# A change to a kernel

A Trainium2 kernel in raw Bass. Each change is traced through the code before it is run; then its result is given, and at the end why.

## The inputs

From the reference program:

~~~python
D_MODEL = 1024
BATCH = 1
SEQ = 256
DEPTH = 2
N_META = 16
D_ATTN = 512
D_REC = 512
D_MIX = D_ATTN + D_REC
ATTN_HEADS = 4
ATTN_HEAD_DIM = 64
V_HEAD_DIM = 2 * ATTN_HEAD_DIM
ROPE_DIM = ATTN_HEAD_DIM // 4
ROPE_THETA = 500000.0
REC_BLOCKS = 8
REC_BLOCK_DIM = D_REC // REC_BLOCKS
CONV_WIDTH = 4
LRU_C = 8.0
D_FF = -(-8 * D_MODEL // (3 * 256)) * 256
Q_BLOCK = 128
EPS = 1e-6
N_IN = 3 * D_ATTN + 2 * D_REC
GRID_W = 64
CTX_LEN = 256
NEG_INF = -1e30
MIX_WIDTH = D_MODEL
A_GROUPS = 4
A_CHUNK = 128
A_WIDTH = MIX_WIDTH // 2
A_GDIM = A_WIDTH // A_GROUPS
B_HEADS = 8
B_WIDTH = MIX_WIDTH - A_WIDTH
B_HDIM = B_WIDTH // B_HEADS
NA_ROWS = 8
NA_COLS = 16
NA_QCB = NA_COLS
NA_KCB = 2 * NA_COLS
C_HEADS = 16
C_KV_HEADS = 4
C_HDIM = D_MODEL // C_HEADS
C_QBLOCK = 128
ROPE_THETA_2 = 10000.0
D_FF_2 = 2816
CONV_W = 3
N_EVEN = (DEPTH + 1) // 2
N_ODD = DEPTH // 2
IN_AB = 2 * A_WIDTH + 3 * B_WIDTH
IN_C = (C_HEADS + 2 * C_KV_HEADS) * C_HDIM
_drawn_inputs = setup_inputs
def setup_inputs(seed=0):
    out = dict(first_inputs(seed))
    for name, value in second_inputs(seed + 1).items():
        if name != "x":
            out[name + "_2"] = value
    return out
def setup_inputs(seed=0):
    import zlib
    import numpy as np
    out = dict(_drawn_inputs(seed))
    spreads = {}
    factors = {'q_norm_g': 5.636,
     'k_norm_g': 4.985,
     'lambda_q2': 4.035,
     'subln_g': 3.866,
     'b_rg': 8.0,
     'b_ig': 8.0,
     'rec_norm_g': 3.589,
     'norm_ffn_g': 3.559,
     'a_b_s_2': 46.448,
     'a_v_g_2': 64.0,
     'b_rpb_2': 64.0,
     'c_q_g_2': 64.0,
     'c_k_g_2': 64.0,
     'conv_b_2': 52.867,
     'ctx_2': 3.201,
     'c_ctx_2': 3.305,
     'b_ada_2': 8.0,
     'norm_g_2': 6.278}
    for name, (base, spread) in spreads.items():
        noise = np.random.default_rng([zlib.crc32(name.encode()), seed]).standard_normal(out[name].shape)
        drawn = base * np.exp(spread * noise) if base else spread * noise
        out[name] = __import__('jax').numpy.asarray(drawn.astype(out[name].dtype))
    for name, factor in factors.items():
        out[name] = (out[name] * factor).astype(out[name].dtype)
    return out
~~~

## The kernel

This version passes the check below. Parts that the changes do not touch are left out, as marked.

~~~python
import math
from contextlib import ExitStack
import numpy as np
import concourse.bass as bass
from concourse import mybir
F32 = mybir.dt.float32
F32R = mybir.dt.float32r
ACT = mybir.ActivationFunctionType
ALU = mybir.AluOpType
AX_X = mybir.AxisListType.X
P = 128
D = 1024
KD = D // P
META = 16
SEQ = 256
CTX = 256
T1 = META + SEQ
T2 = SEQ + CTX
FF = 2816
# ... lines 20 to 25 stand in the diff
def rotation(half, width, dims):
    m = np.zeros((P, P), np.float32)
    for base in range(0, P, width):
        for d in range(half):
            m[base + half + d, base + d] = -1.0
# ... lines 31 to 42 left out
def rope_tables_second():
    t = np.arange(SEQ)
    inv = (np.float32(10000.0) ** (-np.arange(16, dtype=np.float32) / np.float32(16))).astype(np.float32)
    rows = (t // 64).astype(np.float32)[:, None] * inv
    cols = (t % 64).astype(np.float32)[:, None] * inv
# ... lines 48 to 51 left out
def constant_columns():
    ident = np.eye(P, dtype=np.float32)
    ones = np.ones((P, P), np.float32)
    bones = np.kron(np.eye(2, dtype=np.float32), np.ones((64, 64), np.float32))
    both = np.concatenate([ident, ones, bones], 1)
# ... lines 57 to 60 left out
    first = np.concatenate([c1, s1, causal, rotation(8, 64, 16)], 1)
# ... lines 62 to 64 left out
    c0 = np.clip(qc - 8, 0, 48)
# ... lines 66 to 88 left out
def program(nc, hT, ctxT, params, lamv, wgate, wsb, rpb, c_both, c_first, c_second,
            w_in1, w_out1, w_gu1, w_dn1, w_ada, w_in2, w_out2, w_qkv, w_outc, w_up2, w_dn2, out):
    ctx = ExitStack()
    with ctx:
        def sb(name, cols, dt=F32):
            return ctx.enter_context(nc.sbuf_tensor(name, [P, cols], dt))
        sems = {}
        def S(name):
            if name not in sems:
                sems[name] = ctx.enter_context(nc.semaphore(name))
            return sems[name]
        TH = T1 + CTX
# ... lines 101 to 104 left out
        WH_t = sb("WH_t", 2 * CH, F32R)
        WL_t = sb("WL_t", 2 * CH, F32R)
        Y = sb("Y", 4096)
        tmp = sb("tmp", 5200)
        cboth = sb("cboth", 384)
        cphase = sb("cphase", 2080)
        par = sb("par", NPARAM)
        small = sb("small", 64)
        ada = sb("ada", 2 * 96)
# ... lines 114 to 119 stand in the diff
        AL_t = sb("AL_t", FH * 512, F32R)
        PA = ctx.enter_context(nc.psum_tensor("PA", [P, 4, 512], F32))
        PB = ctx.enter_context(nc.psum_tensor("PB", [P, 4, 512], F32))
        def tiles(t, start, n, width):
            return t[:, start:start + n * width].rearrange("p (n w) -> p n w", w=width)
        H = tiles(H_t, 0, KD, TH)
# ... lines 126 to 133 stand in the diff
        ident, ones, bones = cboth[:, 0:128], cboth[:, 128:256], cboth[:, 256:384]
        adav = tiles(ada, 0, 48, 4)
        def pcol(name, i=0, n=1):
            c = PARAM[name][0] + i
            return par[:, c:c + n]
# ... lines 139 to 152 left out
        total = {}
        def take(key, n):
            base = total.get(key, 0)
            total[key] = base + n
# ... lines 157 to 178 stand in the diff
        H2 = H[:, :, META:TH]
        prj1 = tiles(big, 0, 20, T1)
        prj2 = tiles(big, 0, 20, 512)
        lins = []
        def linear(*a, **k):
            L = Linear(*a, **k)
            if lins:
                lins[-1].next = L
            lins.append(L)
            return L
        plan = []
        class Norm:
            def __init__(self, kind, l, T, src, groups, after):
                self.kind, self.l, self.T, self.src, self.groups, self.after = kind, l, T, src, groups, after
                n = KD * len(groups)
                self.q0 = take("n_sq", KD)
                self.r0 = take("n_rt", 1)
                self.x0 = take("n_xn", n if kind == "pre" else 0)
                self.xr0 = take("x_ready", n if kind == "pre" else 0)
# ... lines 198 to 228 stand in the diff
            else:
# ... lines 230 to 245 stand in the diff
        F0 = 1536 + 4 * T1
        glu_g = [tmp[:, F0 + j * T1:F0 + (j + 1) * T1] for j in range(2)]
        glu_p = [tmp[:, F0 + (2 + j) * T1:F0 + (3 + j) * T1] for j in range(2)]
        conv = [[tmp[:, F0 + (2 * j + x) * 512:F0 + (2 * j + x + 1) * 512] for x in range(2)] for j in range(2)]
        def tapv(l, t):
            return pcol(("fcw", l), t * 2 * FT, 2 * FT)
        def biasv(l):
            return pcol(("fcb", l), 0, 2 * FT)
# ... lines 254 to 294 left out
        raw_loaded = [S(f"raw_loaded{i}") for i in range(RAW)]
        raw_done = [S(f"raw_done{i}") for i in range(RAW)]
        def repeat(eng, n, step, body):
            groups = n // step
# ... lines 299 to 302 left out
            else:
                groups = 0
            for s in range(groups * step, n):
                body(0, s)
        def first(i, s, n):
            return isinstance(i, int) and s < n
        def before_norm(eng, idx):
# ... lines 310 to 313 left out
            if what == "linear":
                if prev.kind == "add":
                    eng.wait_ge(S("of_dve"), prev.d0 + prev.n * prev.outs)
                else:
                    eng.wait_ge(S("of_act"), prev.a0 + prev.n * prev.outs)
# ... lines 319 to 325 left out
        def _(sp):
            sp.dma_start(par[:, :], params).then_inc(S("par_loaded"), 16)
            sp.dma_start(tmp[:, 4096:4096 + LAM_COLS], lamv).then_inc(S("par_loaded"), 16)
            sp.dma_start(cboth[:, :], c_both).then_inc(S("cboth_loaded"), 16)
            sp.dma_start(H1, hT.rearrange("(k p) t -> p k t", p=P)).then_inc(S("hT_loaded"), 16)
            sp.dma_start(H2[:, :, SEQ:T2], ctxT.rearrange("(k p) t -> p k t", p=P)).then_inc(S("ctx_loaded"), 16)
            nf = c_first.shape[1]
            def load(i, s, L, which):
# ... lines 334 to 347 stand in the diff
                        for which in range(L.mul):
                            load(i, s, L, which)
                    repeat(sp, L.n, L.step, body)
                    if L is lins[0]:
                        sp.dma_start(cphase[:, 0:nf], c_first).then_inc(S("cfirst_loaded"), 16)
                        sp.dma_start(cphase[:, nf:nf + 1024], wgate).then_inc(S("cfirst_loaded"), 16)
            sp.wait_ge(S("post"), total["post"])
            sp.dma_start(out.rearrange("(k p) t -> p k t", p=P), H2[:, :, 0:SEQ]).then_inc(S("stored"), 16)
# ... lines 356 to 374 stand in the diff
                            elif L.kind in ("add", "conv"):
                                pe.wait_ge(S("of_dve"), L.d0 + o - 3 + i * (L.outs * L.step))
                            elif oo == 0:
                                pe.wait_ge(S("of_act"), L.a0 + s - 1 + i * L.step)
# ... lines 379 to 401 stand in the diff
                    pe.wait_ge(S("n_sq"), n.q0 + k + 1)
                    pe.matmul(PB[:, 0, 0:n.T], ones, sqb[k % 2][:, 0:n.T], start=(k == 0),
                              stop=(k == KD - 1)).then_inc(S("n_sum"), 1)
            def mix1_pe(pe, l):
                ps = [PB[:, :, 0:T1], PA[:, :, 0:T1]]
# ... lines 407 to 550 left out
            def mix3_pe(pe, xr0):
# ... lines 552 to 574 left out
                def scores(u):
# ... lines 576 to 578 left out
                    r = slice(64 * c, 64 * c + 64)
                    pe.matmul(PA[:, u % 2, :], prj2[r, j, b * 128:(b + 1) * 128], prj2[r, 8 + j // 4, :],
                              start=True, stop=True).then_inc(S("a3_s"), 1)
                def value(v, kb):
# ... lines 583 to 589 stand in the diff
                    linear_pe(x)
                elif what == "norm":
                    norm_pe(x)
                elif what == "mix1":
# ... lines 594 to 598 left out
        @block.vector
        def _(dve):
            count = [0]
            def link(ins):
# ... lines 603 to 663 stand in the diff
            def norm_dve(n):
                T = n.T
                dve.wait_ge(S("n_rt"), n.r0 + 1)
                link(dve.reciprocal(rt[:, 0:T], rt[:, 0:T]))
# ... lines 668 to 674 left out
                for j in range(len(items)):
                    k, g = items[j]
                    a, b = n.groups[g][:2]
                    if n.kind == "pre" and j >= 4:
                        dve.wait_ge(S("x_ready"), n.xr0 + j - 3)
# ... lines 680 to 693 left out
            def low(n, items, xnv, j):
                k, g = items[j]
                a, b, _, shift = n.groups[g]
                dve.wait_ge(S("n_hi"), n.x0 + j + 1)
                if shift is None:
                    dve.tensor_tensor(XL[:, k, a:b], xnv(j), XHf[:, k, a:b], ALU.subtract).then_inc(S("x_ready"), 1)
                else:
# ... lines 701 to 706 stand in the diff
                last = dve.tensor_tensor_reduce(sc[:, 0:64], tmp[:, a:a + 64], tmp[:, a + 64:a + 128], 1.0, 0.0,
                                                ALU.mult, ALU.add, lsum[:, j:j + 1])
                link(last)
            dve.tensor_scalar(cqg8, pcol("cqg"), 0.125, None, ALU.mult).then_inc(S("lam_dot"), 1)
# ... lines 711 to 724 left out
            link(dve.tensor_scalar(p, z2, 1.0 / 17, None, ALU.mult))
            for c in (15, 13, 11, 9, 7, 5, 3):
                link(dve.scalar_tensor_tensor(p, p, 1.0 / c, z2, ALU.add, ALU.mult))
            link(dve.scalar_tensor_tensor(p, p, 1.0, z, ALU.add, ALU.mult))
# ... lines 729 to 738 stand in the diff
                for l in range(2):
                    for v in range(2):
                        def m(what):
                            c = ((l * 2 + v) * 5 + what) * 8
# ... lines 743 to 751 left out
            def mix1_dve(l):
                groups = [prj1[:, 0:4, :], prj1[:, 4:8, :]]
                SQ, RT, TM = [sp1(0), sp1(1)], [sp1(2), sp1(3)], sp1(4)
                ps = [PB[:, :, 0:T1], PA[:, :, 0:T1]]
# ... lines 756 to 782 left out
                def combine(u):
# ... lines 784 to 792 left out
                    dve.scalar_tensor_tensor(m1_A[b][0:nq, 0:nk], m1_P[b][0:nq, 1, 0:nk], rr[b][0:nq, 1:2],
                                             m1_A[b][0:nq, 0:nk], ALU.mult, ALU.add).then_inc(S("at_a"), 1)
# ... lines 795 to 804 left out
                dve.tensor_tensor(XL[:, 0:4, 0:T1], OB, XHf[:, 0:4, 0:T1], ALU.subtract).then_inc(S("x_ready"), 1)
# ... lines 806 to 836 left out
                dve.tensor_tensor(XL[:, 4:8, 0:T1], U, XHf[:, 4:8, 0:T1], ALU.subtract).then_inc(S("x_ready"), 1)
            def mix2_dve(xr0):
# ... lines 839 to 845 left out
                dve.tensor_tensor(VA, VA, g_mu.unsqueeze(1).to_broadcast([P, 4, 512]), ALU.subtract).then_inc(S("g_vc"), 1)
# ... lines 847 to 852 left out
                def low2(g):
                    dve.wait_ge(S("g_hi"), g + 1)
                    dve.tensor_tensor(XL[:, g, :], g_s[g % 2], XHf[:, g, :], ALU.subtract).then_inc(S("x_ready"), 1)
                for g in range(4):
                    dve.wait_ge(S("g_m"), g + 1)
                    if g >= 2:
                        dve.wait_ge(S("x_ready"), xr0 + g - 1)
# ... lines 860 to 868 left out
            def attend(name, T0, U, width, xr0, place):
# ... lines 870 to 875 left out
                def norm(u):
# ... lines 877 to 881 left out
                def lowv(v):
                    k, row, col = place(v)
                    dve.wait_ge(S("a_hi"), T0 // 2 + v + 1)
                    dve.tensor_tensor(XL[row:row + 64, k, col:col + 256], PB[row:row + 64, v % 2, 0:256],
                                      XHf[row:row + 64, k, col:col + 256], ALU.subtract).then_inc(S("x_ready"), 1)
# ... lines 887 to 893 left out
            def mix3_dve(xr0):
                for g in range(3):
                    src, nt, T = m3_group(g)
                    SQ, RT, TM = m3_SQ(g), m3_RT(g), m3_TM(g)
                    ps = m3_ps(g)
# ... lines 899 to 924 left out
        @block.scalar
        def _(act):
            count = [0]
            def link(ins):
# ... lines 929 to 982 stand in the diff
            def norm_act(n, idx):
                T = n.T
                before_norm(act, idx)
                for k in range(KD):
                    if k >= 2:
                        act.wait_ge(S("n_sum"), n.q0 + k - 1)
                    act.activation(sqb[k % 2][:, 0:T], n.src[:, k, 0:T], ACT.Square).then_inc(S("n_sq"), 1)
                act.wait_ge(S("n_sum"), n.q0 + KD)
                act.activation(rt[:, 0:T], PB[:, 0, 0:T], ACT.Sqrt, bias=eps, scale=1.0 / D).then_inc(S("n_rt"), 1)
# ... lines 992 to 994 left out
                for k in range(KD):
                    for a, b, _, shift in n.groups:
                        act.wait_ge(S("n_xn"), n.x0 + j + 1)
                        x = xn4[j % 4][:, 0:b - a]
                        if shift is None:
                            ins = act.activation(XH[:, k, a:b], x, ACT.Copy)
                        else:
                            ins = act.activation(XH[:, k, a:b], x, ACT.Identity, bias=shiftc(n.l, shift, k))
# ... lines 1003 to 1016 stand in the diff
                SQ, RT = [sp1(0), sp1(1)], [sp1(2), sp1(3)]
                ps = [PB[:, :, 0:T1], PA[:, :, 0:T1]]
                for g in range(2):
                    act.activation(SQ[g], groups[g], ACT.Square).then_inc(S("qk_sq"), 1)
                act.wait_ge(S("qk_sum"), 2 * l + 1)
                act.activation(RT[0], ps[0], ACT.Sqrt, bias=eps, scale=1.0 / 64).then_inc(S("qk_rt"), 1)
                for t in range(3):
                    act.wait_ge(S("v_T"), 3 * l + t + 1)
                    act.activation(m1_V[:, t, :], PA[:, t, :], ACT.Copy).then_inc(S("v_ev"), 1)
                act.wait_ge(S("qk_sum"), 2 * l + 2)
                act.activation(RT[1], ps[1], ACT.Sqrt, bias=eps, scale=1.0 / 64).then_inc(S("qk_rt"), 1)
# ... lines 1028 to 1042 left out
                def evac_O(h):
                    act.wait_ge(S("at_o"), 4 * l + h + 1)
                    act.activation(sp1(1)[:, h, :], PB[:, 3, 0:T1], ACT.Copy).then_inc(S("at_oe"), 1)
# ... lines 1046 to 1056 left out
                act.activation(sp1(2), PA[:, :, 0:T1], ACT.Sqrt, bias=eps, scale=1.0 / 128).then_inc(S("o_rt"), 1)
                act.wait_ge(S("o_n"), l + 1)
                act.activation(XH[:, 0:4, 0:T1], sp1(1), ACT.Copy).then_inc(S("o_hi"), 1)
                XC, RG, IG = prj1[:, 0:4, :], prj1[:, 4:8, :], prj1[:, 8:12, :]
                XR, GA = prj1[:, 12:16, :], prj1[:, 16:20, :]
                for i in range(4):
                    ins = act.activation(XC[:, i, :], XR[:, i, :], ACT.Identity, bias=pcol(("cb", l), i),
                                         scale=pcol(("cw", l), 12 + i))
# ... lines 1065 to 1081 left out
                act.activation(sp1(1)[:, 0, :], PB[:, 0, 0:T1], ACT.Sqrt, bias=eps, scale=1.0 / 512).then_inc(S("lr_rt"), 1)
                act.wait_ge(S("lr_n"), l + 1)
                act.activation(XH[:, 4:8, 0:T1], sp1(4), ACT.Copy).then_inc(S("lr_hi"), 1)
# ... lines 1085 to 1161 left out
        def _(pool):
# ... lines 1163 to 1166 left out
            for r in range(4):
                for h in range(8):
                    q2, half = r // 2, r % 2
                    src = bass.AP(rpb.tensor, h * 465 + (7 - r) * 31 + 15 - 63, [[1, 64], [31, 4], [1, 64]])
                    dst = Y[half * 64:half * 64 + 64, (h * 2 + q2) * 256:(h * 2 + q2 + 1) * 256]
                    pool.dma_start(dst.rearrange("p (a b) -> p a b", a=4), src).then_inc(S("rpb_loaded"), 16)
def tiles_of(w, k0, kt, group):
    n = w.shape[1] // P
    t = w[k0 * P:(k0 + kt) * P].reshape(kt, P, n // group, group, P)
    return np.ascontiguousarray(t.transpose(2, 1, 3, 0, 4)).reshape(n // group, P, group * kt * P)
# ... lines 1177 to 1182 left out
def kernel(**inputs):
# ... lines 1184 to 1217 left out
    both, first_c, second_c = constant_columns()
    arrays = {
# ... lines 1220 to 1224 left out
        "wsb": np.concatenate([i["a_w_s_2"][0].transpose(2, 0, 1).reshape(P, 512),
                               np.broadcast_to(i["a_b_s_2"][0].reshape(1, 512), (P, 512))], 1),
        "rpb": i["b_rpb_2"][0],
        "c_both": both, "c_first": first_c, "c_second": second_c,
        "w_in1": np.stack([tiles_of(i["w_in"][l], 0, KD, 2) for l in range(2)]),
# ... lines 1230 to 1236 stand in the diff
        "w_outc": tiles_of(wo, 0, KD, 2),
        "w_up2": np.stack([tiles_of(pairs(i["w_up_2"][l]), 0, KD, 2) for l in range(2)]),
        "w_dn2": np.stack([down(i["w_down_2"][l]) for l in range(2)]),
    }
# ... lines 1241 to 1250 left out
~~~

## The check

Each version is built for the chip and then run in the instruction-level simulator with its race detector on. The run must end, and the outputs must be finite and agree with the reference within bounds. A version can fail by a data race, a semaphore race, a deadlock, NaN or inf, wrong values, a read of memory that it has not written, or a refusal by the build. The simulator fills memory that was never written with NaN and refuses most reads of bytes that still belong to an earlier tile.

## Change 1, to the kernel above

~~~diff
--- before.py
+++ after.py
@@ -20,6 +20,7 @@
 FT = FF // P
 FH = FT // 2
 EPS = 1e-6
+UNITS, UNIT = 4, KD * P
 RAW = 4
 CH = 2048
 BIG_MASK = -1e30
@@ -114,6 +115,7 @@
         mod = sb("mod", 2 * 2 * 40)
         sc = sb("sc", 64)
         cvec_t = sb("cvec_t", 16)
+        cpart_t = sb("cpart_t", 4 * KD, F32R)
         with nc.sbuf_tensor("big", [P, 2 * FH * 512], F32) as big:
             pass
         AH_t = sb("AH_t", FH * 512, F32R)
@@ -126,8 +128,7 @@
         XH, XL = tiles(XH_t, 0, KD, 512), tiles(XL_t, 0, KD, 512)
         XHf = tiles(XH_t.bitcast(F32), 0, KD, 512)
         RAWV = tiles(raw, 0, RAW, CH)
-        WH, WL = tiles(WH_t, 0, 2, CH), tiles(WL_t, 0, 2, CH)
-        WHf = tiles(WH_t.bitcast(F32), 0, 2, CH)
+        WHf = WH_t.bitcast(F32)
         AH, AL = tiles(AH_t, 0, FH, 512), tiles(AL_t, 0, FH, 512)
         AHf = tiles(AH_t.bitcast(F32), 0, FH, 512)
         YV = tiles(Y, 0, KD, 512)
@@ -157,22 +158,58 @@
             return base
         class Linear:
             def __init__(self, kind, src, n, T, rhs, ready, dst=None, tile0=0, kt=KD, ada_src=None,
-                         ada0=0, layer=0, lag=None):
+                         ada0=0, layer=0):
                 self.kind, self.src, self.n, self.T, self.rhs, self.ready = kind, src, n, T, rhs, ready
                 self.dst, self.tile0, self.kt, self.ada_src, self.ada0, self.layer = dst, tile0, kt, ada_src, ada0, layer
                 self.outs = 2 if kt == KD else 1
-                self.cols = self.outs * kt * P
+                self.cols = kt * P
                 self.mul = 2 if ada_src is not None else 1
                 self.step = RAW // self.mul
+                self.tps = self.outs + 2 * (self.mul - 1)
+                self.units = 1 if kt == KD else 2
+                self.lag = UNITS // (self.tps * self.units)
                 self.raw0 = take("raw", n * self.mul)
-                self.w0 = take("w", n)
-                self.o0 = take("out_ready", n * self.outs)
+                self.t0 = take("tile", n * self.tps)
+                self.u0 = take("unit", n * self.tps * self.units)
                 self.a0 = take("of_act", {"copy": n * self.outs, "glu": n}.get(kind, 0))
                 self.d0 = take("of_dve", {"add": n * self.outs, "glu": n, "conv": n * self.outs}.get(kind, 0))
                 self.h0 = take("hid", n if kind in ("glu", "conv") else 0)
                 self.c0 = take("conv", n if kind == "conv" else 0)
-                self.g0 = take("ada", n if ada_src is not None else 0)
                 self.next = None
+                self.flush = None
+            def chunk(self, s, q):
+                return self.raw0 + self.mul * s + q // 2, q % 2
+            def tile(self, i, s, q):
+                return self.t0 + self.tps * s + q + 1 + i * (self.step * self.tps)
+            def split(self, i, s, q):
+                r, part = self.chunk(s, q)
+                return 2 * (r // RAW) + (part + 1 if self.units == 1 else 2) + i * 2
+            def place(self, s, q):
+                return (self.u0 + (self.tps * s + q) * self.units) % UNITS * UNIT
+            def freed(self, i, s):
+                if not (isinstance(i, int) and s + self.lag >= self.n):
+                    return [[(self, i, s + self.lag, q)] for q in range(self.tps)]
+                if self.next is None:
+                    return [[]] * self.tps
+                queue = self.next.head()
+                free = 0
+                for t in range((self.n - self.lag) * self.tps, self.n * self.tps):
+                    free += self.units
+                    now = []
+                    while queue and free >= self.next.units:
+                        free -= self.next.units
+                        now.append((self.next, 0, *queue.pop(0)))
+                    if t == s * self.tps:
+                        rows = []
+                    if t >= s * self.tps:
+                        rows.append(now)
+                    if t == s * self.tps + self.tps - 1:
+                        return rows
+            def head(self):
+                return [(s, q) for s in range(self.lag) for q in range(self.tps)]
+            def group(self, s):
+                a = self.ada0 + s
+                return self.layer * 12 + a // 2, a % 2
         XV = (XH, XL)
         ACTV = (AH, AL)
         H1 = H[:, :, 0:T1]
@@ -198,31 +235,41 @@
                 self.p0 = take("post", 1 if kind == "post" else 0)
         def ffn(l, T, kind, w_up, w_dn, dst, ready, ada_src=None, layer=0):
             for hf in range(2):
-                up = linear(kind, w_up[l], FH, T, XV, ready, ada_src=ada_src, ada0=2 + FH * hf, layer=l,
+                up = linear(kind, w_up[l], FH, T, XV, ready, ada_src=ada_src, ada0=2 + FH * hf, layer=layer,
                             tile0=FH * hf)
                 plan.append(("linear", up))
                 down_kind = "add" if (kind == "glu" or hf == 1) else "copy"
-                dn = linear(down_kind, w_dn[l], KD, T, ACTV, ("hid", up.h0 + FH), dst=dst, kt=FH, tile0=KD * hf)
+                dn = linear(down_kind, w_dn[l], KD, T, ACTV, lambda k, h0=up.h0: ("hid", h0 + k + 1), dst=dst, kt=FH,
+                            tile0=KD * hf)
+                if ada_src is not None and hf == 1:
+                    dn.flush = layer * 12 + 11
                 plan.append(("linear", dn))
+        def tiles_ready(n):
+            return lambda k: ("x_ready", n.xr0 + (k + 1) * len(n.groups))
+        def all_ready():
+            v = total["x_ready"]
+            return lambda k: ("x_ready", v)
         for l in range(2):
             n = Norm("pre", l, T1, H1, [(0, T1, ("mixg", l), None)], None)
             plan.append(("norm", n))
-            rdy = ("x_ready", total["x_ready"])
-            plan.append(("linear", linear("copy", w_in1[l], 2, T1, XV, rdy, dst=prj1, ada_src=w_ada[l], ada0=0, layer=l)))
+            rdy = tiles_ready(n)
+            plan.append(("linear", linear("copy", w_in1[l], 2, T1, XV, rdy, dst=prj1)))
             plan.append(("linear", linear("copy", w_in1[l], 8, T1, XV, rdy, dst=prj1, tile0=4)))
             plan.append(("mix1", l))
             take("x_ready", 2)
-            plan.append(("linear", linear("add", w_out1[l], 4, T1, XV, ("x_ready", total["x_ready"]), dst=H1)))
+            plan.append(("linear", linear("add", w_out1[l], 2, T1, XV, all_ready(), dst=H1,
+                                          ada_src=w_ada[l], ada0=0, layer=l)))
+            plan.append(("linear", linear("add", w_out1[l], 2, T1, XV, all_ready(), dst=H1, tile0=4)))
             n = Norm("pre", l, T1, H1, [(0, T1, ("ffng", l), None)], None)
             plan.append(("norm", n))
-            ffn(l, T1, "glu", w_gu1, w_dn1, H1, ("x_ready", total["x_ready"]), ada_src=w_ada[l])
+            ffn(l, T1, "glu", w_gu1, w_dn1, H1, tiles_ready(n), ada_src=w_ada[l], layer=l)
         plan.append(("mods", 0))
         for l in range(2):
             both = [(0, SEQ, (l, 0, A_MIX), (0, 0)), (SEQ, T2, (l, 1, A_MIX), (0, 1))]
             T = T2 if l == 0 else SEQ
             n = Norm("pre", l, T2, H2, both, None)
             plan.append(("norm", n))
-            rdy = ("x_ready", total["x_ready"])
+            rdy = tiles_ready(n)
             if l == 0:
                 plan.append(("linear", linear("copy", w_in2, 10, T2, XV, rdy, dst=prj2)))
                 plan.append(("mix2", take("x_ready", 4 + 16)))
@@ -230,16 +277,21 @@
                 plan.append(("linear", linear("copy", w_qkv, 4, SEQ, XV, rdy, dst=prj2)))
                 plan.append(("linear", linear("copy", w_qkv, 2, T2, XV, rdy, dst=prj2, tile0=8)))
                 plan.append(("mix3", take("x_ready", 16)))
-            plan.append(("linear", linear("copy", w_out2 if l == 0 else w_outc, 4, T, XV,
-                                          ("x_ready", total["x_ready"]), dst=YV)))
+            plan.append(("linear", linear("copy", w_out2 if l == 0 else w_outc, 4, T, XV, all_ready(), dst=YV)))
             groups = [(0, SEQ, (l, 0, G_MIX), None), (SEQ, T2, (l, 1, G_MIX), None)][:T // SEQ]
             plan.append(("norm", Norm("post", l, T, YV, groups, None)))
             groups = [(0, SEQ, (l, 0, A_FFN), (24, 0)), (SEQ, T2, (l, 1, A_FFN), (24, 1))][:T // SEQ]
-            plan.append(("norm", Norm("pre", l, T, H2, groups, None)))
-            ffn(l, T, "conv", w_up2, w_dn2, YV, ("x_ready", total["x_ready"]), layer=l)
+            n = Norm("pre", l, T, H2, groups, None)
+            plan.append(("norm", n))
+            ffn(l, T, "conv", w_up2, w_dn2, YV, tiles_ready(n), layer=l)
             groups = [(0, SEQ, (l, 0, G_FFN), None), (SEQ, T2, (l, 1, G_FFN), None)][:T // SEQ]
             plan.append(("norm", Norm("post", l, T, YV, groups, None)))
         cvec = cvec_t.rearrange("p (k v) -> p k v", v=2)
+        cpart = cpart_t.rearrange("p (k v) -> p k v", v=4)
+        cpartf = cpart_t.bitcast(F32).rearrange("p (k v) -> p k v", v=4)
+        adag = tiles(ada, 0, 24, 8)
+        ada_rows = Y[0:4, 0:512]
+        fold = small[0:4, 38:40]
         sqb = [tmp[:, 0:512], tmp[:, 512:1024]]
         rt = tmp[:, 1024:1536]
         xn4 = [tmp[:, 1536 + j * T1:1536 + (j + 1) * T1] for j in range(4)]
@@ -334,14 +386,14 @@
                 r = L.raw0 + L.mul * s + which
                 slot = r % RAW
                 if not first(i, r, RAW):
-                    sp.wait_ge(raw_done[slot], r // RAW + i)
+                    sp.wait_ge(raw_done[slot], 2 * (r // RAW) + i * 2)
                 if which:
                     src = L.ada_src[L.ada0 + s + i * L.step]
                 elif L.kt == KD:
                     src = L.src[(L.tile0 if L.kind in ("glu", "conv") else L.tile0 // 2) + s + i * L.step]
                 else:
                     src = L.src[L.tile0 + s + i * L.step]
-                sp.dma_start(RAWV[:, slot, 0:(CH if which else L.cols)], src).then_inc(raw_loaded[slot], 16)
+                sp.dma_start(RAWV[:, slot, 0:(CH if which else L.outs * L.cols)], src).then_inc(raw_loaded[slot], 16)
             for idx, (what, L) in enumerate(plan):
                 if what == "linear":
                     def body(i, s, L=L):
@@ -356,19 +408,26 @@
             sp.wait_ge(S("stored"), 16)
         @block.tensor
         def _(pe):
+            def turn_ada(G, i):
+                pe.wait_ge(S("ada_row"), G + 1 + i)
+                if G:
+                    pe.wait_ge(S("ada_free"), G + i)
+                for t in range(4):
+                    mm = pe.matmul(PB[:, 2, 2 * t:2 * t + 2], ada_rows[:, t * P:(t + 1) * P], fold, start=True, stop=True)
+                mm.then_inc(S("ada_col"), 1)
             def linear_pe(L):
+                if L.flush is not None:
+                    turn_ada(L.flush, 0)
                 if L.a0:
                     pe.wait_ge(S("of_act"), L.a0)
                 if L.d0:
                     pe.wait_ge(S("of_dve"), L.d0)
-                pe.wait_ge(S(L.ready[0]), L.ready[1])
                 T, (hi, lo) = L.T, L.rhs
                 def body(i, s):
-                    r = L.raw0 + L.mul * s
-                    pe.wait_ge(raw_done[r % RAW], r // RAW + 1 + i)
-                    w = (L.w0 + s) % 2
                     for oo in range(L.outs):
                         o = L.outs * s + oo
+                        w = L.place(s, oo)
+                        pe.wait_ge(raw_done[L.chunk(s, oo)[0] % RAW], L.split(i, s, oo))
                         if not first(i, o, 4):
                             if L.kind == "copy":
                                 pe.wait_ge(S("of_act"), L.a0 + o - 3 + i * (L.outs * L.step))
@@ -379,23 +438,27 @@
                             else:
                                 pe.wait_ge(S("of_dve"), L.d0 + s - 1 + i * L.step)
                         for k in range(L.kt):
-                            c = (oo * L.kt + k) * P
-                            for m, (W, X) in enumerate(((WH, hi), (WH, lo), (WL, hi))):
-                                mm = pe.matmul(PA[:, o % 4, 0:T], W[:, w, c:c + P], X[:, k, 0:T],
+                            if s == 0 and oo == 0:
+                                name, value = L.ready(k)
+                                pe.wait_ge(S(name), value)
+                            c = w + k * P
+                            for m, (W, X) in enumerate(((WH_t, hi), (WH_t, lo), (WL_t, hi))):
+                                mm = pe.matmul(PA[:, o % 4, 0:T], W[:, c:c + P], X[:, k, 0:T],
                                                start=(k == 0 and m == 0), stop=(k == L.kt - 1 and m == 2))
                         mm.then_inc(S("out_ready"), 1)
                     if L.ada_src is not None:
-                        g = L.g0 + s
-                        r += 1
-                        pe.wait_ge(raw_loaded[r % RAW], 16 * (r // RAW + 1) + i * 16)
-                        if g >= 2:
-                            pe.wait_ge(S("ada_free"), g - 1 + i * L.step)
-                        for n in range(2):
-                            for k in range(KD):
-                                mm = pe.matmul(PB[:, 1 + g % 2, 2 * n:2 * n + 2],
-                                               RAWV[:, r % RAW, (n * KD + k) * P:(n * KD + k + 1) * P],
-                                               cvec[:, k, :], start=(k == 0), stop=(k == KD - 1))
-                        mm.then_inc(raw_done[r % RAW], 1)
+                        G, half = L.group(s)
+                        if half == 0 and L.ada0 + s:
+                            turn_ada(G - 1, i)
+                        for q in (2, 3):
+                            w = L.place(s, q)
+                            pe.wait_ge(raw_done[L.chunk(s, q)[0] % RAW], L.split(i, s, q))
+                            for n in range(2):
+                                k = 4 * half + 2 * (q - 2) + n
+                                for m, W in enumerate((WH_t, WL_t)):
+                                    mm = pe.matmul(PB[0:4, 1, :], cpart[:, k, :], W[:, w + n * 512:w + (n + 1) * 512],
+                                                   start=(k == 0 and m == 0), stop=(k == KD - 1 and m == 1))
+                            mm.then_inc(S("out_ready"), 1)
                 repeat(pe, L.n, L.step, body)
             def norm_pe(n):
                 for k in range(KD):
@@ -583,7 +646,7 @@
                     g = (v // 2) // 4 * 2 + v % 2
                     return m3_V[:, kb, g * 64:(g + 1) * 64]
                 attend_pe(pe, 32, 32, scores, lambda u: range(4), value, lambda v: (0, v % 2 * 64, 0), xr0)
-            pe.wait_ge(S("cvec_ready"), 1)
+            pe.wait_ge(S("cvec_ready"), 2)
             pe.wait_ge(S("cboth_loaded"), 16)
             for what, x in plan:
                 if what == "linear":
@@ -603,61 +666,70 @@
                 count[0] += 1
                 ins.then_inc(S("dve_chain"), 1)
                 dve.wait_ge(S("dve_chain"), count[0])
-            def split_lo(L, i, s):
-                r, w = L.raw0 + L.mul * s, L.w0 + s
-                dve.wait_ge(S("w_hi"), w + 1 + i * L.step)
-                dve.tensor_tensor(WL[:, w % 2, 0:L.cols], RAWV[:, r % RAW, 0:L.cols], WHf[:, w % 2, 0:L.cols],
-                                  ALU.subtract).then_inc(raw_done[r % RAW], 1)
-            def evac(L, i, s):
+            def split_lo(L, i, s, q):
+                r, part = L.chunk(s, q)
+                w = L.place(s, q)
+                dve.wait_ge(S("w_hi"), L.tile(i, s, q))
+                dve.tensor_tensor(WL_t[:, w:w + L.cols], RAWV[:, r % RAW, part * UNIT:part * UNIT + L.cols],
+                                  WHf[:, w:w + L.cols], ALU.subtract).then_inc(raw_done[r % RAW], L.units)
+            def linear_dve(L):
                 T, st = L.T, L.step
-                if L.kind == "add":
-                    for oo in range(L.outs):
-                        o = L.outs * s + oo
-                        dve.wait_ge(S("out_ready"), L.o0 + o + 1 + i * (L.outs * st))
-                        k = (0 if L.kt == FH else L.tile0) + o + i * (L.outs * st)
-                        dve.tensor_tensor(L.dst[:, k, 0:T], L.dst[:, k, 0:T], PA[:, o % 4, 0:T],
-                                          ALU.add).then_inc(S("of_dve"), 1)
-                elif L.kind == "glu":
-                    dve.wait_ge(S("of_act"), L.a0 + s + 1 + i * st)
-                    dve.wait_ge(S("out_ready"), L.o0 + 2 * s + 2 + i * (2 * st))
-                    dve.tensor_tensor(glu_p[s % 2], glu_g[s % 2], PA[:, (2 * s + 1) % 4, 0:T],
-                                      ALU.mult).then_inc(S("of_dve"), 1)
+                def hidden_low(i, s, prod):
                     dve.wait_ge(S("hid_hi"), L.h0 + s + 1 + i * st)
                     k = s + i * st
-                    dve.tensor_tensor(AL[:, k, 0:T], glu_p[s % 2], AHf[:, k, 0:T],
-                                      ALU.subtract).then_inc(S("hid"), 1)
-                elif L.kind == "conv":
-                    def seg(ap):
-                        return ap.rearrange("p (g t) -> p g t", t=SEQ)
-                    def tap(o, t):
-                        return tapv(L.layer, t)[:, bass.ds(2 * L.tile0 + o + i * (2 * st), 1)]
-                    for x in range(2):
-                        o = 2 * s + x
-                        dve.wait_ge(S("conv_mid"), 2 * L.c0 + o + 1 + i * (2 * st))
-                        c, ps = seg(conv[s % 2][x][:, 0:T]), seg(PA[:, o % 4, 0:T])
-                        dve.scalar_tensor_tensor(c[:, :, 1:SEQ], ps[:, :, 0:SEQ - 1], tap(o, 0), c[:, :, 1:SEQ],
-                                                 ALU.mult, ALU.add).then_inc(S("conv_left"), 1)
-                    for x in range(2):
-                        o = 2 * s + x
-                        dve.wait_ge(S("conv_left"), 2 * L.c0 + o + 1 + i * (2 * st))
-                        c, ps = seg(conv[s % 2][x][:, 0:T]), seg(PA[:, o % 4, 0:T])
-                        dve.scalar_tensor_tensor(c[:, :, 0:SEQ - 1], ps[:, :, 1:SEQ], tap(o, 2), c[:, :, 0:SEQ - 1],
-                                                 ALU.mult, ALU.add).then_inc(S("of_dve"), 1)
-                    dve.wait_ge(S("conv_silu"), L.c0 + s + 1 + i * st)
-                    a, g = (conv[s % 2][x][:, 0:T] for x in range(2))
-                    dve.tensor_tensor(a, a, g, ALU.mult).then_inc(S("conv_prod"), 1)
-                    dve.wait_ge(S("hid_hi"), L.h0 + s + 1 + i * st)
-                    k = s + i * st
-                    dve.tensor_tensor(AL[:, k, 0:T], a, AHf[:, k, 0:T], ALU.subtract).then_inc(S("hid"), 1)
-            def linear_dve(L):
+                    dve.tensor_tensor(AL[:, k, 0:T], prod, AHf[:, k, 0:T], ALU.subtract).then_inc(S("hid"), 1)
                 def body(i, s):
-                    if isinstance(i, int) and s + 2 >= L.n:
-                        if L.next:
-                            split_lo(L.next, 0, s + 2 - L.n)
-                    else:
-                        split_lo(L, i, s + 2)
-                    evac(L, i, s)
-                m = max(L.n - 2, 0)
+                    todo = L.freed(i, s)
+                    def splits(q):
+                        for x in todo[q]:
+                            split_lo(*x)
+                    if L.kind == "add":
+                        for q in range(L.outs):
+                            dve.wait_ge(S("out_ready"), L.tile(i, s, q))
+                            o = L.outs * s + q
+                            k = (0 if L.kt == FH else L.tile0) + o + i * (L.outs * st)
+                            dve.tensor_tensor(L.dst[:, k, 0:T], L.dst[:, k, 0:T], PA[:, o % 4, 0:T],
+                                              ALU.add).then_inc(S("of_dve"), 1)
+                            splits(q)
+                    elif L.kind == "copy":
+                        for q in range(L.outs):
+                            splits(q)
+                    elif L.kind == "glu":
+                        splits(0)
+                        dve.wait_ge(S("of_act"), L.a0 + s + 1 + i * st)
+                        dve.wait_ge(S("out_ready"), L.tile(i, s, 1))
+                        dve.tensor_tensor(glu_p[s % 2], glu_g[s % 2], PA[:, (2 * s + 1) % 4, 0:T],
+                                          ALU.mult).then_inc(S("of_dve"), 1)
+                        for q in range(1, L.tps):
+                            splits(q)
+                        hidden_low(i, s, glu_p[s % 2])
+                    elif L.kind == "conv":
+                        def seg(ap):
+                            return ap.rearrange("p (g t) -> p g t", t=SEQ)
+                        def tap(o, t):
+                            return tapv(L.layer, t)[:, bass.ds(2 * L.tile0 + o + i * (2 * st), 1)]
+                        for x in range(2):
+                            o = 2 * s + x
+                            dve.wait_ge(S("conv_mid"), 2 * L.c0 + o + 1 + i * (2 * st))
+                            c, ps = seg(conv[s % 2][x][:, 0:T]), seg(PA[:, o % 4, 0:T])
+                            dve.scalar_tensor_tensor(c[:, :, 1:SEQ], ps[:, :, 0:SEQ - 1], tap(o, 0), c[:, :, 1:SEQ],
+                                                     ALU.mult, ALU.add).then_inc(S("conv_left"), 1)
+                        for x in range(2):
+                            o = 2 * s + x
+                            dve.wait_ge(S("conv_left"), 2 * L.c0 + o + 1 + i * (2 * st))
+                            c, ps = seg(conv[s % 2][x][:, 0:T]), seg(PA[:, o % 4, 0:T])
+                            dve.scalar_tensor_tensor(c[:, :, 0:SEQ - 1], ps[:, :, 1:SEQ], tap(o, 2), c[:, :, 0:SEQ - 1],
+                                                     ALU.mult, ALU.add).then_inc(S("of_dve"), 1)
+                        splits(0)
+                        dve.wait_ge(S("conv_silu"), L.c0 + s + 1 + i * st)
+                        a, g = (conv[s % 2][x][:, 0:T] for x in range(2))
+                        dve.tensor_tensor(a, a, g, ALU.mult).then_inc(S("conv_prod"), 1)
+                        splits(1)
+                        hidden_low(i, s, a)
+                    if L.kind != "glu":
+                        for q in range(L.outs, L.tps):
+                            splits(q)
+                m = max(L.n - L.lag, 0)
                 repeat(dve, m, L.step, body)
                 for s in range(m, L.n):
                     body(0, s)
@@ -701,6 +773,10 @@
                     dve.scalar_tensor_tensor(XL[:, k, a:b], xnv(j), shiftc(n.l, shift, k), XHf[:, k, a:b],
                                              ALU.add, ALU.subtract).then_inc(S("x_ready"), 1)
             dve.memset(small[:, 0:1], EPS).then_inc(S("eps_ready"), 1)
+            dve.wait_ge(S("cvec_hi"), 1)
+            dve.tensor_tensor(cpart[:, :, 2:4], cvec, cpartf[:, :, 0:2], ALU.subtract).then_inc(S("cvec_ready"), 1)
+            dve.wait_ge(S("cboth_loaded"), 16)
+            dve.tensor_tensor(fold, ident[0:4, 0:2], ident[0:4, 2:4], ALU.add).then_inc(S("cvec_ready"), 1)
             dve.wait_ge(S("par_loaded"), 32)
             for j in range(4):
                 a = 4096 + j * 128
@@ -729,10 +805,10 @@
             link(dve.tensor_scalar(z2, pcol("lru", 0, 8), 0.0, 8.0, ALU.min, ALU.mult))
             link(dve.scalar_tensor_tensor(nls, p, -16.0, z2, ALU.mult, ALU.add))
             dve.tensor_scalar(pls, nls, -1.0, None, ALU.mult).then_inc(S("nls_ready"), 1)
-            split_lo(lins[0], 0, 0)
-            split_lo(lins[0], 0, 1)
+            for s, q in lins[0].head():
+                split_lo(lins[0], 0, s, q)
             def mods_dve():
-                dve.wait_ge(S("ada_free"), 48)
+                dve.wait_ge(S("ada_free"), 24)
                 for l in range(2):
                     for v in range(2):
                         link(dve.tensor_tensor(av(l, v, 0, 48), av(l, v, 0, 48), pcol(("bada", l), 0, 48), ALU.add))
@@ -929,54 +1005,74 @@
                 count[0] += 1
                 ins.then_inc(S("act_chain"), 1)
                 act.wait_ge(S("act_chain"), count[0])
-            def split_hi(L, i, s):
-                r, w = L.raw0 + L.mul * s, L.w0 + s
+            def split_hi(L, i, s, q):
+                r, part = L.chunk(s, q)
+                w = L.place(s, q)
                 act.wait_ge(raw_loaded[r % RAW], 16 * (r // RAW + 1) + i * 16)
-                act.activation(WH[:, w % 2, 0:L.cols], RAWV[:, r % RAW, 0:L.cols], ACT.Copy).then_inc(S("w_hi"), 1)
-            def evac(L, i, s):
+                act.activation(WH_t[:, w:w + L.cols], RAWV[:, r % RAW, part * UNIT:part * UNIT + L.cols],
+                               ACT.Copy).then_inc(S("w_hi"), 1)
+            def ada_columns(G, i):
+                act.wait_ge(S("ada_col"), G + 1 + i)
+                act.activation(adag[:, G + i, :], PB[:, 2, 0:8], ACT.Copy).then_inc(S("ada_free"), 1)
+            def linear_act(L):
                 T, st = L.T, L.step
-                if L.kind == "copy":
-                    for oo in range(L.outs):
-                        o = L.outs * s + oo
-                        act.wait_ge(S("out_ready"), L.o0 + o + 1 + i * (L.outs * st))
-                        k = (0 if L.kt == FH else L.tile0) + o + i * (L.outs * st)
-                        act.activation(L.dst[:, k, 0:T], PA[:, o % 4, 0:T], ACT.Copy).then_inc(S("of_act"), 1)
-                elif L.kind == "glu":
-                    act.wait_ge(S("out_ready"), L.o0 + 2 * s + 1 + i * (2 * st))
-                    act.activation(glu_g[s % 2], PA[:, (2 * s) % 4, 0:T], ACT.Silu).then_inc(S("of_act"), 1)
-                    act.wait_ge(S("of_dve"), L.d0 + s + 1 + i * st)
-                    act.activation(AH[:, s + i * st, 0:T], glu_p[s % 2], ACT.Copy).then_inc(S("hid_hi"), 1)
-                elif L.kind == "conv":
-                    if not first(i, s, 2) or L.tile0:
-                        act.wait_ge(S("hid"), L.h0 + s - 1 + i * st)
-                    for x in range(2):
-                        o = 2 * s + x
-                        act.wait_ge(S("out_ready"), L.o0 + o + 1 + i * (2 * st))
-                        c = 2 * L.tile0 + o + i * (2 * st)
-                        act.activation(conv[s % 2][x][:, 0:T], PA[:, o % 4, 0:T], ACT.Identity,
-                                       bias=biasv(L.layer)[:, bass.ds(c, 1)],
-                                       scale=tapv(L.layer, 1)[:, bass.ds(c, 1)]).then_inc(S("conv_mid"), 1)
-                    act.wait_ge(S("of_dve"), L.d0 + 2 * s + 2 + i * (2 * st))
-                    g = conv[s % 2][1][:, 0:T]
-                    act.activation(g, g, ACT.Silu).then_inc(S("conv_silu"), 1)
-                    act.wait_ge(S("conv_prod"), L.c0 + s + 1 + i * st)
-                    act.activation(AH[:, s + i * st, 0:T], conv[s % 2][0][:, 0:T], ACT.Copy).then_inc(S("hid_hi"), 1)
-                if L.ada_src is not None:
-                    r = L.raw0 + 2 * s + 1
-                    g = L.g0 + s
-                    act.wait_ge(raw_done[r % RAW], r // RAW + 1 + i)
-                    act.activation(adav[:, L.layer * 24 + L.ada0 + s + i * st, :], PB[:, 1 + g % 2, 0:4],
-                                   ACT.Copy).then_inc(S("ada_free"), 1)
-            def linear_act(L):
+                def hidden_high(i, s, prod):
+                    act.activation(AH[:, s + i * st, 0:T], prod, ACT.Copy).then_inc(S("hid_hi"), 1)
                 def body(i, s):
-                    act.wait_ge(S("out_ready"), L.o0 + L.outs * (s + 1) + i * (L.outs * L.step))
-                    if isinstance(i, int) and s + 2 >= L.n:
-                        if L.next:
-                            split_hi(L.next, 0, s + 2 - L.n)
-                    else:
-                        split_hi(L, i, s + 2)
-                    evac(L, i, s)
-                m = max(L.n - 2, 0)
+                    todo = L.freed(i, s)
+                    def done(q):
+                        act.wait_ge(S("out_ready"), L.tile(i, s, q))
+                    def splits(q):
+                        for x in todo[q]:
+                            split_hi(*x)
+                    if L.kind in ("copy", "add"):
+                        for q in range(L.outs):
+                            done(q)
+                            if L.kind == "copy":
+                                o = L.outs * s + q
+                                k = (0 if L.kt == FH else L.tile0) + o + i * (L.outs * st)
+                                act.activation(L.dst[:, k, 0:T], PA[:, o % 4, 0:T], ACT.Copy).then_inc(S("of_act"), 1)
+                            splits(q)
+                    elif L.kind == "glu":
+                        done(0)
+                        if not first(i, s, 2) or L.tile0:
+                            act.wait_ge(S("of_dve"), L.d0 + s - 1 + i * st)
+                        act.activation(glu_g[s % 2], PA[:, (2 * s) % 4, 0:T], ACT.Silu).then_inc(S("of_act"), 1)
+                        splits(0)
+                        done(1)
+                        splits(1)
+                    elif L.kind == "conv":
+                        if not first(i, s, 2) or L.tile0:
+                            act.wait_ge(S("hid"), L.h0 + s - 1 + i * st)
+                        for x in range(2):
+                            o = 2 * s + x
+                            done(x)
+                            c = 2 * L.tile0 + o + i * (2 * st)
+                            act.activation(conv[s % 2][x][:, 0:T], PA[:, o % 4, 0:T], ACT.Identity,
+                                           bias=biasv(L.layer)[:, bass.ds(c, 1)],
+                                           scale=tapv(L.layer, 1)[:, bass.ds(c, 1)]).then_inc(S("conv_mid"), 1)
+                        splits(0)
+                        act.wait_ge(S("of_dve"), L.d0 + 2 * s + 2 + i * (2 * st))
+                        g = conv[s % 2][1][:, 0:T]
+                        act.activation(g, g, ACT.Silu).then_inc(S("conv_silu"), 1)
+                        splits(1)
+                        act.wait_ge(S("conv_prod"), L.c0 + s + 1 + i * st)
+                        hidden_high(i, s, conv[s % 2][0][:, 0:T])
+                    if L.ada_src is not None:
+                        G, half = L.group(s)
+                        if half == 0 and L.ada0 + s:
+                            ada_columns(G - 1, i)
+                        for q in (L.outs, L.outs + 1):
+                            done(q)
+                            splits(q)
+                        if half == 1:
+                            act.activation(ada_rows, PB[0:4, 1, :], ACT.Copy).then_inc(S("ada_row"), 1)
+                    if L.kind == "glu":
+                        act.wait_ge(S("of_dve"), L.d0 + s + 1 + i * st)
+                        hidden_high(i, s, glu_p[s % 2])
+                if L.flush is not None:
+                    ada_columns(L.flush, 0)
+                m = max(L.n - L.lag, 0)
                 repeat(act, m, L.step, body)
                 for s in range(m, L.n):
                     body(0, s)
@@ -1003,14 +1099,16 @@
                         ins.then_inc(S("n_hi"), 1)
                         j += 1
             act.wait_ge(S("par_loaded"), 32)
-            act.activation(cvec_t[:, :], pcol("cvec", 0, 16), ACT.Silu).then_inc(S("cvec_ready"), 1)
+            act.activation(cvec_t[:, :], pcol("cvec", 0, 16), ACT.Silu).then_inc(S("cvec_silu"), 1)
+            act.wait_ge(S("cvec_silu"), 1)
+            act.activation(cpart[:, :, 0:2], cvec, ACT.Copy).then_inc(S("cvec_hi"), 1)
             act.wait_ge(S("lam_dot"), 1)
             act.activation(lsum, lsum, ACT.Exp).then_inc(S("lam_exp"), 1)
             link(act.activation(sc[:, 0:8], pcol("lru", 0, 8), ACT.Abs))
             act.activation(sc[:, 0:8], sc[:, 0:8], ACT.Exp, scale=-1.0).then_inc(S("lru_exp"), 1)
             act.wait_ge(S("eps_ready"), 1)
-            split_hi(lins[0], 0, 0)
-            split_hi(lins[0], 0, 1)
+            for s, q in lins[0].head():
+                split_hi(lins[0], 0, s, q)
             def mix1_act(l, before):
                 act.wait_ge(S("of_act"), before.a0 + before.n * before.outs)
                 groups = [prj1[:, 0:4, :], prj1[:, 4:8, :]]
@@ -1230,7 +1328,7 @@
         "w_out1": np.stack([tiles_of(i["w_out"][l], 0, KD, 2) for l in range(2)]),
         "w_gu1": np.stack([tiles_of(pairs(i["w_gu"][l]), 0, KD, 2) for l in range(2)]),
         "w_dn1": np.stack([down(i["w_down"][l]) for l in range(2)]),
-        "w_ada": np.stack([tiles_of(i["w_ada_2"][l], 0, KD, 2) for l in range(2)]),
+        "w_ada": i["w_ada_2"].reshape(2, 2, 4, P, 12, 512).transpose(0, 4, 1, 3, 2, 5).reshape(2, 24, P, CH),
         "w_in2": tiles_of(i["w_in_ab_2"][0], 0, KD, 2),
         "w_out2": tiles_of(i["w_out_ab_2"][0], 0, KD, 2),
         "w_qkv": tiles_of(wq, 0, KD, 2),
~~~

### Trace

1. The hunks in order.
- Constants: UNITS=4, UNIT=1024; new `cpart_t` (32 F32R columns); WH_t and WL_t become flat.
- Linear: new tile, unit, chunk, split, place and freed arithmetic over `raw_done`, `w_hi` and `out_ready`.
- Plan: the first `w_ada` pieces move from w_in1 to w_out1; readiness becomes per k.
- New views: `adag`, `ada_rows`=Y[0:4,0:512], `fold`=small[0:4,38:40].
- SP: doubled `raw_done` counts.
- PE: `turn_ada`, PB bank 2; ada sums in PB bank 1, partitions 0-3.
- DVE and ACT: interleaved splits, cpart, `ada_col`, `ada_row`, `ada_free`. Host: new `w_ada` layout.

2. Weight slots. A kt=8 plain linear has tps 2, units 1, lag 2; with ada it has tps 4, lag 1; kt=11 has tps 1, units 2, lag 2. Each product lag·tps·units is 4, so `place(s,q)` equals `place(s+lag,q)`. kt=11 writes 1408 columns. Every preceding unit total (4, 16, 8, 4, 44, 16, 22) is even, so it starts at 0 or 2048 and ends by 3456 of 4096. Nothing runs past the buffer.

3. Can a split overwrite weights in use? ACT runs `done(q)` before `splits(q)`, so PE has finished that tile before WH_t is rewritten. DVE waits `w_hi >= L.tile(...)` before WL_t, and that tile number follows ACT's `done`. At a linear's end, `freed` accumulates units: conv to down gives free=1 (nothing), 2 (one tile), 1, 2; down to glu gives two tiles per free. The order matches the head of the next linear, so the counters agree.

4. Raw slots. A KD chunk gets two increments of 1; a down chunk gets one of 2. SP reusing r=4 waits 2; r=10 in slot 2 waits 4, meaning r=2 and r=6 both split. PE for r=10, part 0, waits 5 and part 1 waits 6. In a loop each trip covers four raw chunks (`step` is 4 or 2·mul), adding `i*2`. The glu loop has m=10, trips of 2, and its last s=10 is static. These counts close.

5. Deadlock in glu? At s, ACT does tile 0, Silu, splits(0), tile 1, splits(1), then ada, then waits for the product. DVE does splits(0), the product, splits(1..3), then the hidden low part. DVE's splits(2,3) need ACT's ada work, which needs PE's ada tiles; those need no DVE action of this step beyond weights split at s-1. SP's chunk for s+1 needs raw use of s-1. No cycle appears. Conv: ACT issues splits(0) before waiting for `of_dve` and splits(1) before `conv_prod`; DVE consumes them at matching points. No cycle there either.

6. glu scratch. `glu_g[s % 2]` now waits `of_dve >= L.d0+s-1`, the product of s-2. At the start of half 1, ACT has already waited for half 0's last product at its hidden write. glu_p reuse on DVE follows `hid_hi` of s-2.

7. Per-k readiness. PE waits `n.xr0+(k+1)*len(groups)` for input k, or `hid` h0+k+1 in down. XH, XL and AH, AL pieces are complete at those counts, as low parts follow high ones. Could early outputs hit norm scratch? xn4 ends at F0, where glu and conv begin; copies go to prj. ACT and DVE finish the norm before evacuating. This closes.

8. Ada groups. w_out1 does a=0,1; the two glu halves do 2..12 and 13..23. Group 6 is split across a down linear, which uses only PA, so PB bank 1 keeps its sum. Turns occur for G=0..10, the flush does 11: twelve per layer, 24 in all, matching `mods_dve`. Layer 1's G=12 waits `ada_row` 13 and `ada_free` 12.

9. Does `if G:` drop a guard? For base G=0 in a loop with i=1, `ada_free` is not awaited. PE still waits `ada_row >= 2`, raised by an ACT instruction after `ada_columns(0)` on ACT's strict-FIFO queue, as the Trainium skill's PSUM page states. PB bank 2 and bank 1 reuse both stand behind that. `ada_rows` is rewritten only after ACT waited `ada_col` for the previous turn.

10. Values. cpart holds hi and lo vectors in four columns; hi and lo weights are both multiplied, and fold adds rows 0+2 and 1+3. Host layout (l, g, half, p, kk, 512) matches k=4·half+2(q-2)+n. Output column 8G+2t+v equals the old flat index 2(4G+t)+v. Stationary [128,4], moving [128,512], one bank: legal. `cvec_ready` 2 covers both cpart and fold; ACT waits `cvec_silu` before its copy.

11. PB against mix1: w_out1 waits for all x_ready, hence after mix1's PSUM readers. Bank 0 alone serves the norm.

12. Y. Pool's rpb DMAs write Y at columns 0-511 of partitions 0-63, overlapping `ada_rows`. Do they start before the last turn? The Pool lines before them are left out, so their wait cannot be read. A wait tied only to mix1 would be a race; one behind the modulation step would close it.

13. Space. With H 16,896 bytes, XH and XL 32,768, raw 32,768, W 32,768, Y 16,384, tmp 20,800, A 45,056 and the small ones, par aside, the sum is about 209,400 of about 212,800.

14. The printed arithmetic closes everywhere. The riskiest access is `ada_rows` in Y: its ACT-to-PE reuse is closed by `act.wait_ge(S("ada_col"), G + 1 + i)`, while its order against Pool rests on an unseen line. A pass is expected, with a data race on Y as the main alternative.

Verdict before the run: it passes the check (chance of passing: 60 in 100).

### Result

The version passed the check.

## Why change 1 passed

A near version failed with a data race:

~~~text
PsumBankConflict: PSUM bank conflict (core 0): Activation READ(PB) and the earlier PE WRITE(PB) both use PSUM bank 6, partitions 0-31, and nothing orders them: the earlier instruction is PE instruction #3276 and engine Activation is only synchronized with PE instructions through #3272.
Prior Instruction I-3289 :  PE Matmult out=[dt.float32@PB_set+1030:[[2048, 128], [1, 2]]] in=[dt.float32@small_set+38:[[64, 4], [1, 2]], dt.float32@Y_set+384:[[4096, 4], [1, 128]]] start_tensor_calc=True stop_tensor_calc=True tile_size=(32, 128) tile_position=(0, 0)  update:S[ada_col]++1
[cut]
~~~

From that version to this one:

~~~diff
--- before.py
+++ after.py
@@ -449,5 +449,5 @@
                     if L.ada_src is not None:
                         G, half = L.group(s)
-                        if half == 0 and G:
+                        if half == 0 and L.ada0 + s:
                             turn_ada(G - 1, i)
                         for q in (2, 3):
@@ -1061,5 +1061,5 @@
                     if L.ada_src is not None:
                         G, half = L.group(s)
-                        if half == 0 and G:
+                        if half == 0 and L.ada0 + s:
                             ada_columns(G - 1, i)
                         for q in (L.outs, L.outs + 1):
~~~

The easiest place to break is the start of layer 1. `group` gives `G` = 12, `half` = 0 for the first ada piece there, but group 11 was already turned by the flush (`dn.flush = layer * 12 + 11`). The line that keeps this right is `if half == 0 and L.ada0 + s:`, on PE and on ACT. It is 0 at the first piece of either layer, and nonzero at the other even pieces 2 to 22. Each layer therefore makes 11 turns in its bodies and one by flush: 24 in all, one `ada_col` increment each.

The near version tested `half == 0 and G`. That also skips layer 0, but at `G` = 12 it calls `turn_ada(11, i)` again. Its waits, `ada_row` 12 and `ada_free` 11, are already met. On ACT, `ada_columns(11, i)` waits for `ada_col` 12, which the flush already supplied, so the read of PB bank 2 is not ordered after the second turn.

The message fits. PB bank 2 is PSUM bank 6 after PA's four banks. The write at offset 1030 = 1024 + 6, with Y at 384, is t = 3, the last of four matmuls. ACT was synchronized only through #3272, just before those four. The message does not name the layer, but the two guards differ only at `G` = 12, so the fault starts in layer 1. That unordered accesses by two engines to one bank and quadrant conflict is the message's rule, and the PSUM page agrees.

On a chip. No chip run of this version is shown, and a pass in the simulator leaves that open.

The trace in hindsight. The forecast was right. Step 8 decided it: its count of turns 0 to 10 plus flush 11, twelve per layer, is correct. It did not quote the guard `L.ada0 + s` or test it at `G` = 12, the exact point where the near version fails. Step 9 rightly closed the skipped `ada_free` wait through `ada_row`.

Step 4 is false in "`step` is 4 or 2·mul": `RAW // self.mul` gives 4 or 2, and `step` times `mul` is the four chunks per trip. Step 2's list of unit totals leaves out the 20 of w_in2 (`n` = 10, two tiles each); it is even too, so the conclusion stands.

Step 12 rested on left-out Pool lines; the result shows that no race on Y was reported. Step 13 left out the width of `par`; the build accepted the total.

To carry over. When a pipelined hand-off is delayed by one group and the last group of a layer is flushed separately, run the guard at the first group of the second layer: a test on the global group number repeats the flush there, and its semaphore waits are already satisfied.
